# A change to a kernel

A Trainium2 kernel in raw Bass. Each change is traced through the code before it is run; then its result is given, and at the end why.

## The inputs

From the reference program:

~~~python
D_MODEL = 1024
BATCH = 1
SEQ = 512
DEPTH = 2
N_MIXERS = 2
HEAD_DIM = 64
V_DIM = 2 * HEAD_DIM
N_HEADS = D_MODEL // V_DIM
QK_WIDTH = N_HEADS * 2 * HEAD_DIM
V_WIDTH = N_HEADS * V_DIM
ROT_DIM = HEAD_DIM // 4
ROPE_THETA = 500000.0
Q_BLOCK = 128
CONV_WIDTH = 3
CONV_DIM = D_MODEL
D_FF = 4 * D_MODEL
EPS = 1e-6
N_ATTN = (DEPTH + 1) // 2
N_CONV = DEPTH // 2
N_A_LAYERS = DEPTH // 2
N_B_LAYERS = DEPTH - N_A_LAYERS
DN_ALPHA = (2 * DEPTH) ** 0.25
DN_BETA = (8 * DEPTH) ** -0.25
SSD_EXPAND = 2
SSD_D_INNER = SSD_EXPAND * D_MODEL
SSD_HEAD_DIM = 64
SSD_N_HEADS = SSD_D_INNER // SSD_HEAD_DIM
SSD_N_GROUPS = 8
SSD_HEADS_PER_GROUP = SSD_N_HEADS // SSD_N_GROUPS
SSD_D_STATE = 128
SSD_CONV = 4
SSD_CHUNK = 128
SSD_GN = SSD_N_GROUPS * SSD_D_STATE
SSD_CONV_DIM = SSD_D_INNER + 2 * SSD_GN
SSD_IN_DIM = 2 * SSD_D_INNER + 2 * SSD_GN + SSD_N_HEADS
SSD_DT_MIN = 0.001
SSD_DT_MAX = 0.1
MLA_N_HEADS = D_MODEL // 128
MLA_Q_RANK = 384
MLA_KV_RANK = 256
MLA_NOPE = 128
def setup_inputs(seed=0):
    out = dict(first_inputs(seed))
    for name, value in second_inputs(seed + 1).items():
        if name != "x":
            out[name + "_2"] = value
    return out
def setup_inputs(seed=0):
    import zlib
    import numpy as np
    out = dict(_drawn_inputs(seed))
    spreads = {}
    factors = {'attn_lambda_q2': 8.0,
     'norm_mlp_post': 3.092,
     'ssd_conv_b_2': 8.0,
     'ssd_D_2': 8.0,
     'ssd_norm_g_2': 8.0,
     'kv_norm_g_2': 8.0,
     'kv_up_k_2': 3.083,
     'q_down_proj_2': 2.676,
     'q_norm_g_2': 8.0,
     'q_up_proj_2': 2.731,
     'ffn_conv_b_2': 6.678}
    for name, (base, spread) in spreads.items():
        noise = np.random.default_rng([zlib.crc32(name.encode()), seed]).standard_normal(out[name].shape)
        drawn = base * np.exp(spread * noise) if base else spread * noise
        out[name] = __import__('jax').numpy.asarray(drawn.astype(out[name].dtype))
    for name, factor in factors.items():
        out[name] = (out[name] * factor).astype(out[name].dtype)
    return out
~~~

## The kernel

This version passes the check below. Parts that the changes do not touch are left out, as marked.

~~~python
import math
from contextlib import ExitStack, contextmanager
import numpy as np
import concourse.bass as bass
from concourse import mybir
F32 = mybir.dt.float32
F32R = mybir.dt.float32r
I32 = mybir.dt.int32
ACT = mybir.ActivationFunctionType
ALU = mybir.AluOpType
AX_X = mybir.AxisListType.X
P = 128
T = 512
TB = T // P
D = 1024
DT_ = D // P
# ... lines 17 to 19 left out
RING = 6
LEAD = 4
TABLES = RING - 1
SLAB = 1024
# ... lines 24 to 37 left out
FFN_HALVES = (10, 12)
MLA_NOPE, MLA_ROPE = 128, 64
# ... lines 40 to 43 left out
TRI = {0: (0, 0), 1: (1, 0), 2: (2, 0), 3: (1, 384)}
TRI_W = (512, 512, 256)
def vector_columns():
    at, n = {}, 0
# ... lines 48 to 51 left out
        at[name] = n
# ... lines 53 to 55 left out
    at, n = {}, 0
    for name, k in (("ident", P), ("ones", P), ("rot", P), ("rot2", P), ("mask", P), ("sel", HPG * P),
                    ("cos", T), ("sin", T), ("gmask", GROUPS)):
        at[name] = n
# ... lines 60 to 63 left out
        self.name, self.iters, self.slabs, self.ring = name, iters, slabs, ring
        self.first = None
# ... lines 66 to 72 left out
        self.slot, self.k, self.width, self.source, self.use, self.freed = slot, k, width, source, use, freed
def loop(eng, n, start=0):
    return range(start, n)
SECTIONS = ("attention", "mlp 0", "conv", "mlp 1", "ssd", "ffn 0", "mla", "ffn 1")
def program(nc, a, out, sections=SECTIONS):
# ... lines 78 to 80 left out
    def sb(name, shape, dt=F32):
        return ctx.enter_context(nc.sbuf_tensor(name, shape, dt))
    xT = sb("xT", [P, DT_, T])
# ... lines 84 to 86 left out
    wl = nc.alloc_sbuf_tensor_at("wl", [P, RING, SLAB], F32R, offset=stg_offset)
    wh = sb("wh", [P, RING, SLAB], F32R)
    hh = sb("hh", [P, DT_, T], F32R)
    hl = sb("hl", [P, DT_, T], F32R)
    bh = sb("bh", [P, 16, T], F32R)
    bl = sb("bl", [P, 16, T], F32R)
# ... lines 93 to 97 left out
    tmp = sb("tmp", [P, 6, T])
# ... lines 99 to 103 left out
    ps = ctx.enter_context(nc.psum_tensor("ps", [P, 8, T], F32))
    ident, ones = con[:, C["ident"]:C["ident"] + P], con[:, C["ones"]:C["ones"] + P]
    rot, rot2 = con[:, C["rot"]:C["rot"] + P], con[:, C["rot2"]:C["rot2"] + P]
    ident_r, mask_r = cr[:, 0:P], cr[:, P:2 * P]
# ... lines 108 to 115 left out
    lam2 = sm[:, 61:63]
    half_mean, shift_left, shift_sq, shift_scaled = (ln[:, 4 * k:4 * k + 4] for k in range(4))
    def new(name):
        return ctx.enter_context(nc.semaphore(name))
    class s:
# ... lines 121 to 123 left out
        multiplied = new("multiplied")
# ... lines 125 to 136 left out
        cross_bc = new("cross_bc")
        acc_sq = new("acc_sq")
        half_sum = new("half_sum")
# ... lines 140 to 146 stand in the diff
        stat_used = new("stat_used")
        var_done = new("var_done")
# ... lines 149 to 154 left out
        h_lo = new("h_lo")
# ... lines 156 to 173 left out
        lam_sum = new("lam_sum")
        lam_exp = new("lam_exp")
        lam_done = new("lam_done")
# ... lines 177 to 183 stand in the diff
        v_hi = new("v_hi")
        v_lo = new("v_lo")
        scores_done = new("scores_done")
# ... lines 187 to 199 left out
        o_norm = new("o_norm")
# ... lines 201 to 282 left out
    stream = []
    def stage(name, iters, slabs, ring=RING):
        stream.append(Stage(name, iters, slabs, ring))
        return stream[-1]
    def square_stage(name, w, m_tiles, per, kparts, col0=0, krow0=0):
        slabs = []
# ... lines 289 to 349 left out
    slabs = []
    last_in, uses = [None] * RING, [0] * RING
    tables_read = None
    for st in stream:
        st.first = len(slabs)
        if st.name == "ssd out":
            tables_read = st.first
        for i in range(st.iters):
            for k, width, source in st.slabs:
                slot = min(range(st.ring), key=lambda x: -1 if last_in[x] is None else last_in[x])
# ... lines 360 to 366 left out
        for slab in slabs[first:end]:
# ... lines 368 to 371 left out
    class Split:
        def __init__(self):
            self.hi_next = self.lo_next = 0
        def hi(self, act, end):
            while self.hi_next < min(end, len(slabs)):
                slab = slabs[self.hi_next]
                act.wait_ge(s.landed[slab.slot], 16 * slab.use + 16)
                w = slice(0, slab.k * slab.width)
                act.activation(wh[:, slab.slot, w], stg[:, slab.slot, w], ACT.Copy).then_inc(s.hi_done, 1)
                self.hi_next += 1
        def lo(self, pool, end):
            while self.lo_next < min(end, len(slabs)):
                slab = slabs[self.lo_next]
# ... lines 385 to 389 left out
    split = Split()
    def lead(st):
        return LEAD - RING + st.ring
    def hi_after(act, st, pos, i):
        split.hi(act, st.at(pos, i) + 1 + lead(st))
# ... lines 395 to 400 left out
    def product(pe, po, lh, ll, rh, rl, start, stop):
        pe.matmul(po, lh, rh, start=start, stop=False)
        pe.matmul(po, lh, rl, start=False, stop=False)
        return pe.matmul(po, ll, rh, start=False, stop=stop)
    def multiply(pe, st, pos, i, po, xh, xl, x0, col0=0, m=P, first=True, last=True, signal=True, ready=None):
        slab = slabs[st.at(pos, i)]
        slot, k, width = slab.slot, slab.k, slab.width
# ... lines 408 to 432 left out
    class Dense:
        def __init__(self, st, xh, xl, parts, ready, kind, gather=None, from_parts=False, tail=0):
# ... lines 435 to 460 left out
        def together(self, pe):
            for n in range(self.early):
                pe.wait_ge(s.lo_done, self.st.at(n, 0) + 1)
            for j in range(DT_):
                self.ready(pe, j)
                for n in range(self.early):
                    slab = slabs[self.st.at(n, 0)]
# ... lines 468 to 575 left out
        def shifted_gpsimd(self, pool):
            def low(n):
                lo_after(pool, self.st, (n % self.tiles + 1) * self.parts - 1, n // self.tiles)
            def more(k, n):
# ... lines 580 to 596 left out
        def evict(self, dve, n, po, cols=slice(0, T)):
# ... lines 598 to 605 left out
        def vector(self, dve):
# ... lines 607 to 611 left out
            for j, i, t in self.order():
                wait_product(dve, st, (t + 1) * self.parts - 1, i)
                m, po = tile(acc, j), ps[:, self.bank_of(j), :]
# ... lines 615 to 620 left out
                else:
                    self.evict(dve, j, po).then_inc(s.acc_done, 1)
# ... lines 623 to 631 left out
        def done(self, eng, j):
            eng.wait_ge(s.acc_done, SEED + self.before + j + 1)
    tiles_before = [0]
    hidden_before = [0]
    class Up:
# ... lines 637 to 645 left out
        def tensor(self, pe):
            for i in loop(pe, self.st.iters, int(self.norm)):
                for t in range(4):
                    pe.wait_ge(s.bank_free, 4 * i + (SEED + self.before + t - 3))
                    multiply(pe, self.st, t, i, ps[:, t, :], hh, hl, 0)
# ... lines 651 to 656 stand in the diff
        def scalar(self, act):
            for i in loop(act, self.st.iters):
                for t in range(4):
# ... lines 660 to 662 left out
                    hi_after(act, self.st, t, i)
# ... lines 664 to 666 left out
                    act.activation(tile(bh, 4 * i + t), tmp[:, 2 + t % 2, :], ACT.Copy).then_inc(s.hid_hi, 1)
        def vector(self, dve):
            for i in loop(dve, self.st.iters):
                for t in range(4):
# ... lines 671 to 674 left out
                    dve.tensor_tensor(tile(bl, 4 * i + t), tmp[:, 2 + t % 2, :],
                                      tile(bh, 4 * i + t).bitcast(F32), ALU.subtract).then_inc(s.hid_lo, 1)
# ... lines 677 to 689 left out
    class Reduction:
# ... lines 691 to 693 left out
        def __init__(self, n, width, eps, bank, bank_in=7):
# ... lines 695 to 728 left out
        def spread(self, pe):
            pe.wait_ge(s.diag_done, self.r + 1)
            pe.matmul(ps[:, self.bank, :], ones, diag[:], start=True, stop=True).then_inc(s.bc_done, 1)
# ... lines 732 to 747 left out
    class Deferred:
# ... lines 749 to 778 left out
        def ready(self, pe, k):
            pe.wait_ge(s.h_lo, self.h + k + 1)
    class DeferredSpread:
# ... lines 782 to 785 left out
        def ready(self, pe, k):
            pe.wait_ge(s.h_lo, self.h + k + 1)
    class Plain:
# ... lines 789 to 791 left out
        def ready(self, pe, k):
            pe.wait_ge(s.h_lo, self.h + k + 1)
    class PreNorm:
# ... lines 795 to 802 left out
        def scalar(self, act):
            split.hi(act, 1)
            act.wait_ge(s.vec_in, 16)
            for j in range(DT_):
                x_loaded(act, j)
                act.activation(hh[:, j, :], xT[:, j, :], ACT.Copy, scale=self.g(j)).then_inc(s.h_hi, 1)
                if j % 4 == 3:
                    split.hi(act, 2 + j // 4)
# ... lines 811 to 816 stand in the diff
            for j in range(DT_):
                dve.wait_ge(s.h_hi, self.h + j + 1)
                dve.scalar_tensor_tensor(hl[:, j, :], xT[:, j, :], self.g(j), hh[:, j, :].bitcast(F32), ALU.mult,
                                         ALU.subtract).then_inc(s.h_lo, 1)
# ... lines 821 to 824 left out
        def stat(self, pe):
            pe.wait_ge(s.const_r, 2)
            pe.wait_ge(s.sq_sum, SEED + self.g0 + DT_ + 1)
            for b in range(TB):
                end = pe.matmul(ps[:, self.BANK, b:b + 1], gather[:, b * P:(b + 1) * P], ones[:, 0:1], start=b == 0,
                                stop=True, skip_group_check=True)
# ... lines 831 to 834 left out
        def spread(self, pe):
            pe.wait_ge(s.cross_rstd, self.v0["cross_rstd"] + 1)
            for b in range(TB):
                end = pe.transpose(ps[:, self.BANK, b * P:(b + 1) * P], rstd4[:, b:b + 1].to_broadcast([P, P]), ident)
            end.then_inc(s.cross_bc, 1)
# ... lines 840 to 852 left out
    class Crossing:
# ... lines 854 to 873 left out
        def tail_products(self, pe, half):
            d = self.dense
            st, cols = d.st, half_columns(half)
            for n in self.tail:
                i, t = n // d.tiles, n % d.tiles
                po = ps[:, self.bank[half, n], cols]
                self.bank_free(pe, half, n)
                x0 = 0
                for q in range(d.parts):
                    pos = t * d.parts + q
                    slab = slabs[st.at(pos, i)]
                    pe.wait_ge(s.lo_done, st.at(pos, i) + 1)
                    for j in range(slab.k):
                        w = slice(j * slab.width, (j + 1) * slab.width)
                        end = product(pe, po, wh[:, slab.slot, w], wl[:, slab.slot, w], d.xh[:, x0 + j, cols],
                                      d.xl[:, x0 + j, cols], x0 + j == 0, q == d.parts - 1 and j == slab.k - 1)
                        if j == slab.k - 1:
                            if half == 1:
                                end.then_inc(s.multiplied, 1)
                            elif q == d.parts - 1:
                                end.then_inc(s.tail_mm, 1)
                        yield
                    x0 += slab.k
        def bank_free(self, pe, half, n):
            d = self.dense
            if half == 1 or d.parts == 1:
# ... lines 900 to 902 left out
        def head_products(self, pe, half):
            parts = self.next.head(pe)
            cols = half_columns(half)
# ... lines 906 to 921 stand in the diff
            for n, _ in enumerate(self.tail_products(pe, 1)):
                if n == self.STAT:
                    self.stat(pe, 0)
                if n == self.SPREAD:
                    self.spread(pe, 0)
            pe.wait_ge(s.acc_done, SEED + self.dense.before + self.dense.full)
            if not self.next:
                self.stat(pe, 1)
                self.spread(pe, 1)
                return
            for half in range(2):
                for j in self.head_products(pe, half):
                    if half == 0 and j == 1:
                        self.stat(pe, 1)
                    if half == 0 and j == 4:
                        self.spread(pe, 1)
# ... lines 938 to 1025 left out
        def done(self, eng, j, half=1):
            eng.wait_ge(s.x_new, self.x + half * DT_ + j + 1)
    class SquareCrossing(Crossing):
        squares = gather
        def __init__(self, gain, layer, dense, then, factor=None):
# ... lines 1031 to 1041 left out
        def spread(self, pe, half):
            bank = self.bank[half, DT_ - 1]
            pe.wait_ge(s.cross_rstd, self.r0 + half + 1)
            for b in (2 * half, 2 * half + 1):
                end = pe.transpose(ps[:, bank, b * P:(b + 1) * P], rstd4[:, b:b + 1].to_broadcast([P, P]), ident)
            end.then_inc(s.cross_bc, 1)
# ... lines 1048 to 1070 left out
        def first(self, dve, half, j):
# ... lines 1072 to 1082 left out
    class LayerCrossing(Crossing):
# ... lines 1084 to 1111 left out
        def spread(self, pe, half):
            bank = self.bank[half, DT_ - 1]
            pe.wait_ge(s.ln_small, self.l0 + 3 * half + 3)
            for src, at in ((rstd4, half), (shift_scaled, 1 - half)):
                for b in range(2):
                    c = 2 * half + b
                    end = pe.transpose(ps[:, bank, at * T // 2 + b * P:at * T // 2 + (b + 1) * P],
                                       src[:, c:c + 1].to_broadcast([P, P]), ident)
            end.then_inc(s.cross_bc, 1)
        def source(self, j):
            return xT[:, j, :]
        def high(self, act, half, j):
# ... lines 1124 to 1126 left out
            if self.next:
                act.activation(hh[:, j, cols], acc[:, j, cols], ACT.Identity, bias=b, scale=g).then_inc(s.h_hi, 1)
            act.activation(xT[:, j, cols], acc[:, j, cols], ACT.Identity, bias=b, scale=g).then_inc(s.x_new, 1)
# ... lines 1130 to 1132 left out
        def variance(self, dve, half):
# ... lines 1134 to 1141 left out
            dve.scalar_tensor_tensor(stat4[:, b], ps[:, bank, n0 + 2:n0 + 4], 1.0 / D, shift_sq[:, b], ALU.mult,
                                     ALU.subtract).then_inc(s.cross_var, 1)
        def scaled(self, dve, half):
            b = slice(2 * half, 2 * half + 2)
            dve.wait_ge(s.cross_rstd, self.r0 + half + 1)
            dve.tensor_tensor(shift_scaled[:, b], shift_left[:, b], rstd4[:, b], ALU.mult).then_inc(s.ln_small, 1)
        def first(self, dve, half, j):
# ... lines 1149 to 1153 left out
        def second(self, dve, half, j):
            cols, k = half_columns(half), half * DT_ + j
            m = acc[:, j, cols]
            dve.wait_ge(s.normed, self.n + 2 * k + 1)
# ... lines 1158 to 1164 stand in the diff
    POFF = {0: 0, 1: 128, 2: 384, 3: 768}
    def attended(eng_transpose, src, done):
        for kt in (0, 1, 3, 2):
            bank, off = TRI[kt]
            for b in range(kt, TB):
                end = eng_transpose(ps[:, bank, off + (b - kt) * P:off + (b - kt + 1) * P],
                                    src[:, POFF[b] + kt * P:POFF[b] + (kt + 1) * P], ident)
# ... lines 1172 to 1179 stand in the diff
            self.st, self.h = st, h
# ... lines 1181 to 1200 stand in the diff
        def values(self, pe, h):
            pe.wait_ge(s.at_lo, 3 * h + 3)
            for b in range(TB):
                for kt in range(b + 1):
                    t, off = TRI[kt]
                    w = slice(off + (b - kt) * P, off + (b - kt + 1) * P)
                    k = slice(kt * P, (kt + 1) * P)
                    end = product(pe, ps[:, 4, b * P:(b + 1) * P], bh[:, self.A_ + t, w], bl[:, self.A_ + t, w],
                                  bh[:, self.V_, k], bl[:, self.V_, k], kt == 0, kt == b)
# ... lines 1210 to 1219 left out
        def out_transposed(self, pe, h, v_head):
            pe.wait_ge(s.v_lo, TB * v_head + TB)
            pe.wait_ge(s.o_norm, h + 1)
# ... lines 1223 to 1225 left out
        def tensor(self, pe):
            for c in range(3):
# ... lines 1228 to 1246 stand in the diff
                    pe.wait_ge(s.ot_lo, h + SEED)
                else:
                    pe.wait_ge(s.v_lo, TB)
                self.project(pe, h + 1, 2)
# ... lines 1251 to 1261 left out
        def exps(self, act, h):
            for n, b in enumerate(ORDER):
                act.wait_ge(s.negmax, 4 * h + MAXED[b])
                for c in range(2):
                    bank, off = SCORE[c, b]
                    w = (b + 1) * P
# ... lines 1268 to 1277 stand in the diff
                act.activation(bh[:, self.A_ + b, 0:TRI_W[b]], ps[:, b, 0:TRI_W[b]], ACT.Copy).then_inc(s.at_hi, 1)
        def out_squares(self, act, h):
            act.wait_ge(s.pv_done, h + 1)
            for b in range(TB):
                act.activation(tmp[:, 5, b * P:(b + 1) * P], ps[:, 4, b * P:(b + 1) * P], ACT.Square,
# ... lines 1283 to 1291 stand in the diff
            act.wait_ge(s.vt_done, h + 1)
            act.wait_ge(s.cross_rstd, 1)
            for b in range(TB):
                k = slice(b * P, (b + 1) * P)
                act.activation(bh[:, self.V_, k], ps[:, 7, k], ACT.Copy, scale=rstd4[:, b:b + 1]).then_inc(s.v_hi, 1)
        def out_hi(self, act, h):
# ... lines 1298 to 1305 stand in the diff
                self.exps(act, h)
# ... lines 1307 to 1313 stand in the diff
                self.qk_hi(act, h + 1)
                self.raw(act, h + 1, 2)
# ... lines 1316 to 1325 left out
        def softmax(self, dve, h):
            for n, b in enumerate(ORDER):
                for c in range(2):
                    bank, off = SCORE[c, b]
                    dve.wait_ge(s.scores_done, 8 * h + SCORED[b][c])
                    dve.reduce_max(mx[:, 2 * n + c:2 * n + c + 1], ps[:, bank, off:off + (b + 1) * P],
                                   axis=AX_X).then_inc(s.max_done, 1)
# ... lines 1333 to 1347 left out
        def probs_lo(self, dve, h):
            for b in range(3):
                dve.wait_ge(s.at_hi, 3 * h + b + 1)
                w = slice(0, TRI_W[b])
                dve.tensor_tensor(bl[:, self.A_ + b, w], ps[:, b, w], bh[:, self.A_ + b, w].bitcast(F32),
                                  ALU.subtract).then_inc(s.at_lo, 1)
# ... lines 1354 to 1356 left out
        def rope(self, dve, h, c):
            dve.wait_ge(s.rot_done, 2 * h + c + 1)
            dve.tensor_tensor(tmp[:, 3 + c, :], ps[:, 5 + c, :], self.sin, ALU.mult).then_inc(s.rope_done, 1)
            dve.tensor_tensor(tmp[:, c, :], tmp[:, c, :], self.cos, ALU.mult).then_inc(s.rope_done, 1)
            dve.wait_ge(s.rope_done, 6 * h + 3 * c + 2)
            dve.tensor_tensor(tmp[:, c, :], tmp[:, c, :], tmp[:, 3 + c, :], ALU.add).then_inc(s.rope_done, 1)
        def out_scaled(self, dve, h):
            dve.wait_ge(s.o_rstd, h + 1)
            dve.tensor_tensor(tmp[:, 5, :].rearrange("p (b e) -> p b e", b=TB),
                              ps[:, 4, :].rearrange("p (b e) -> p b e", b=TB),
# ... lines 1367 to 1378 stand in the diff
            dve.wait_ge(s.v_hi, TB * h + TB)
            for b in range(TB):
                k = slice(b * P, (b + 1) * P)
                dve.scalar_tensor_tensor(bl[:, self.V_, k], ps[:, 7, k], rstd4[:, b:b + 1],
                                         bh[:, self.V_, k].bitcast(F32), ALU.mult, ALU.subtract).then_inc(s.v_lo, 1)
        def out_lo(self, dve, h):
            dve.wait_ge(s.ot_hi, h + 1)
            dve.scalar_tensor_tensor(tile(bl, h), ps[:, 7, :], subg, tile(bh, h).bitcast(F32),
                                     ALU.mult, ALU.subtract).then_inc(s.ot_lo, 1)
        def vector(self, dve):
            self.rope(dve, 0, 0)
            self.rope(dve, 0, 1)
            self.qk_lo(dve, 0)
            self.v_low(dve, 0)
            def body(h, before):
# ... lines 1394 to 1399 left out
                self.qk_lo(dve, h + 1)
# ... lines 1401 to 1409 left out
            self.out_norm(dve, HEADS - 1)
            self.out_scaled(dve, HEADS - 1)
# ... lines 1412 to 1418 stand in the diff
                    lo_after(pool, self.st, 2, h + 1)
                pool.wait_ge(s.o_var, h + 1)
# ... lines 1421 to 1423 left out
    class ShortConv:
# ... lines 1425 to 1429 left out
        def tensor(self, pe):
            def tiles(i, u):
                for n, read in enumerate((s.c_copied, s.conv_u, s.gated)):
                    pe.wait_ge(read, 2 * i + (SEED + u - 1))
                    multiply(pe, self.st, 3 * u + n, i, ps[:, 3 * u + n, :], hh, hl, 0)
            multiply(pe, self.st, 3, 0, ps[:, 3, :], hh, hl, 0)
            self.h.red.spread(pe)
            for n in (1, 2):
                multiply(pe, self.st, 3 + n, 0, ps[:, 3 + n, :], hh, hl, 0)
            for i in loop(pe, 4, 1):
# ... lines 1440 to 1445 stand in the diff
            for i in loop(act, 4):
                for u in range(2):
                    if i == 0 and u == 0:
                        self.h.red.ready(act)
                        act.activation(self.r, ps[:, 7, :], ACT.Copy).then_inc(s.conv_factor, 1)
                        act.activation(self.r_squared, ps[:, 7, :], ACT.Square).then_inc(s.conv_factor, 1)
                    act.wait_ge(s.conv_u, 2 * i + (SEED + u + 1))
                    act.activation(tmp[:, 3 * u + 2, :], tmp[:, 3 * u + 1, :], ACT.Copy,
                                   scale=v("conv_w", 16 + 2 * i + u)).then_inc(s.conv_scaled, 1)
                    hi_after(act, self.st, 3 * u + 1, i)
                    act.wait_ge(s.gated, 2 * i + (SEED + u + 1))
                    act.activation(tile(bh, 2 * i + u), tmp[:, 3 * u, :], ACT.Copy).then_inc(s.hid_hi, 1)
                    hi_after(act, self.st, 3 * u + 2, i)
        def vector(self, dve):
            self.h.red.vector(dve)
            dve.wait_ge(s.conv_factor, 2)
            for i in loop(dve, 4):
                for u in range(2):
# ... lines 1464 to 1482 left out
                    dve.tensor_tensor(tile(bl, 2 * i + u), t0, tile(bh, 2 * i + u).bitcast(F32),
                                      ALU.subtract).then_inc(s.hid_lo, 1)
# ... lines 1485 to 1487 left out
    class GatedUp:
        def __init__(self, st, layer, tile0, h):
            self.fresh = tile0 == 0
            self.st, self.w0, self.b0, self.h = st, layer * 3 * 2 * FFN_T + tile0, layer * 2 * FFN_T + tile0, h
            self.before = tally("ffn_bank", 4 * st.iters)
            self.n = tally("ffn_tiles", 2 * st.iters)
# ... lines 1494 to 1499 stand in the diff
        def taps(self, n, tap, i, u):
            return v("ffn_w", 2 * i + (self.w0 + tap * 2 * FFN_T + n * FFN_T + u))
        def tensor(self, pe):
            for i in loop(pe, self.st.iters, int(self.fresh)):
                for t in range(4):
                    pe.wait_ge(s.conv_read, 4 * i + (SEED + self.before + t - 3))
                    multiply(pe, self.st, t, i, ps[:, t, :], hh, hl, 0)
        def scalar(self, act):
            for i in loop(act, self.st.iters):
                for u in range(2):
                    act.wait_ge(s.hid_lo, 2 * i + (self.hid + u - 1))
                    for n in range(2):
                        wait_product(act, self.st, 2 * u + n, i)
                        act.activation(tmp[:, 3 * u + n, :], ps[:, 2 * u + n, :], ACT.Identity,
                                       bias=v("ffn_b", 2 * i + (self.b0 + n * FFN_T + u)),
                                       scale=self.taps(n, 2, i, u)).then_inc(s.ffn_scaled, 1)
                        hi_after(act, self.st, 2 * u + n, i)
                    act.wait_ge(s.conv_read, 4 * i + (SEED + self.before + 2 * u + 1))
                    act.activation(tmp[:, 3 * u + 2, :], tmp[:, 3 * u, :], ACT.Tanh, scale=0.5).then_inc(s.ffn_gate, 1)
                    act.wait_ge(s.ffn_hidden, 2 * i + (self.n + u + 1))
                    act.activation(tile(bh, 2 * i + u), tmp[:, 3 * u + 1, :], ACT.Copy).then_inc(s.hid_hi, 1)
        def vector(self, dve):
            for i in loop(dve, self.st.iters):
                for u in range(2):
# ... lines 1524 to 1537 left out
                    dve.tensor_tensor(tile(bl, 2 * i + u), value, tile(bh, 2 * i + u).bitcast(F32),
                                      ALU.subtract).then_inc(s.hid_lo, 1)
        def gpsimd(self, pool):
            lo_stage(pool, self.st)
    class Latents:
# ... lines 1543 to 1549 left out
        def tensor(self, pe):
            for pos in (4, 5):
                multiply(pe, self.st, pos, 0, ps[:, pos, :], hh, hl, 0)
            pe.wait_ge(s.kvq_copied, 4)
            pe.matmul(ps[:, 3, :], rot2[0:64, :], acc[0:64, 2, :], start=True, stop=True).then_inc(s.kr_rot, 1)
# ... lines 1555 to 1560 stand in the diff
            split.hi(act, self.st.end)
            for j in range(2):
                act.wait_ge(s.kvq_copied, j + 1)
                self.kv.square(act, j, acc[:, j, :])
            self.h.done(act, DT_ - 1)
            for n, table in enumerate((self.sin, self.cos)):
# ... lines 1567 to 1572 left out
            for n, (t, put) in enumerate(zip(self.TILES, self.PUT)):
                act.wait_ge(s.kvq_norm, n + 1)
                act.activation(hh[:, put, :], acc[:, t, :], ACT.Copy).then_inc(s.kvq_hi, 1)
            act.activation(hh[64:P, 5, :], acc[64:P, 3, :], ACT.Copy, scale=0.0).then_inc(s.kr_zero, 1)
            act.activation(hl[64:P, 5, :], acc[64:P, 3, :], ACT.Copy, scale=0.0).then_inc(s.kr_zero, 1)
            act.wait_ge(s.kr_done, 3)
            act.activation(hh[0:64, 5, :], acc[0:64, 2, :], ACT.Copy).then_inc(s.kvq_hi, 1)
# ... lines 1580 to 1630 left out
    class LatentAttention:
        QN, QR, KN, V_, A_ = 8, 9, 10, 11, 12
        WHERE = {3: (0, 0), 2: (1, 0), 0: (1, 384), 1: (2, 0)}
        SCORED = {3: 1, 2: 3, 0: 3, 1: 4}
        prob = acc[:, 0:3, :].rearrange("p a t -> p (a t)")
        scale = (MLA_NOPE + MLA_ROPE) ** -0.5
# ... lines 1637 to 1641 left out
        def project_kv(self, pe, h):
            multiply(pe, self.st, 1, h, ps[:, 6, :], hh, hl, 0)
            slab = slabs[self.st.at(2, h)]
            slot, k, width = slab.slot, slab.k, slab.width
# ... lines 1646 to 1653 left out
        def scores(self, pe, h):
            pe.wait_ge(s.m_lo, 3 * h + 3)
            for b in (3, 2, 0, 1):
                bank, off = self.WHERE[b]
                n = (b + 1) * P
                q, po = slice(b * P, n), ps[:, bank, off:off + n]
# ... lines 1660 to 1667 left out
        def values(self, pe, h):
            pe.wait_ge(s.m_v_lo, h + 1)
            pe.wait_ge(s.m_out_lo, h + SEED)
            for kt in range(TB):
                t, off = TRI[kt]
# ... lines 1673 to 1704 left out
        def exps(self, act, h):
            for n, b in enumerate((3, 2, 0, 1)):
                act.wait_ge(s.m_negmax, 4 * h + MAXED[b])
                bank, off = self.WHERE[b]
# ... lines 1709 to 1712 left out
        def raw(self, act, h):
            wait_product(act, self.st, 0, h)
            act.activation(tmp[0:64, 0, :], ps[0:64, 4, :], ACT.Copy).then_inc(s.m_raw, 1)
            act.activation(bh[:, self.QN, :], ps[:, 5, :], ACT.Copy).then_inc(s.m_hi, 1)
# ... lines 1717 to 1756 left out
        def softmax(self, dve, h):
            for n, b in enumerate((3, 2, 0, 1)):
                bank, off = self.WHERE[b]
# ... lines 1760 to 1770 left out
        def low(self, dve, h, n, t, src, rows=P):
# ... lines 1772 to 1819 left out
    CUM = [wh[:, TABLES, 0:T], wh[:, TABLES, T:2 * T], wl[:, TABLES, 256:512]]
    CUM_G = [bh[:, 15, :], bl[:, 15, :], bh[:, 14, 256:512]]
    neg_cum, dt_nat = stg[:, TABLES, 0:P], stg[:, TABLES, P:2 * P]
    exp_a = sm[0:SSD_H, 63:64]
    class StepSizes:
        def __init__(self, st, ssd):
            self.st, self.ssd = st, ssd
# ... lines 1827 to 1832 stand in the diff
        def turn_in(self, pe):
            pe.wait_ge(s.dt_done, 1)
# ... lines 1835 to 1843 left out
        def turn(self, pe):
            pe.wait_ge(s.cum_done, 4)
            for r in range(TB):
                row, off = TRI[r]
                end = pe.transpose(ps[:, 5, r * SSD_H:(r + 1) * SSD_H], xT[0:SSD_H, row, off:off + P],
                                   ident[0:SSD_H, 0:SSD_H])
            end.then_inc(s.cum_t, 1)
        def scalar(self, act):
            hi_after(act, self.st, 0, 0)
            act.activation(exp_a, v("A_log")[0:SSD_H], ACT.Exp).then_inc(s.dt_exp, 1)
        def exponent(self, act):
            act.wait_ge(s.dt_done, 3)
            act.activation(acc[:, 2, 0:P], acc[:, 2, 0:P], ACT.Exp, scale=-1.0).then_inc(s.dt_exp, 1)
# ... lines 1857 to 1882 left out
        def running(self, dve):
# ... lines 1884 to 1888 left out
            for r in range(TB):
                row, off = TRI[r]
# ... lines 1891 to 1906 left out
    class Ssd:
# ... lines 1908 to 1916 left out
        def project(self, pe, i, pos):
            j = i + self.g0
            if pos in (1, 2):
                pe.wait_ge(s.z_silu, 2 * j + (SEED + pos - 2))
            else:
                pe.wait_ge(s.sc_conv, 4 * j + (SEED + max(0, pos - 2)))
            multiply(pe, self.st, pos, i - self.i0, ps[:, pos % 3, :], hh, hl, 0)
        def cb_products(self, pe, i):
# ... lines 1925 to 1927 left out
            for r in (0, 1, 3, 2):
                row, off = TRI[r]
# ... lines 1930 to 1934 left out
        def decays(self, pe, i, k):
# ... lines 1936 to 1941 left out
            for r in (0, 1, 3, 2):
                row, off = TRI[r]
# ... lines 1944 to 1948 left out
        def outputs(self, pe, i, k):
# ... lines 1950 to 1952 left out
            for r in range(TB):
                row, off = TRI[r]
# ... lines 1955 to 2031 left out
        def scaled(self, act, i, n):
# ... lines 2033 to 2038 left out
            act.activation(tmp[:, 1 + 2 * (n % 2), :], ps[:, n % 3, :], ACT.Identity, bias=self.conv_col(i, n, 4),
                           scale=self.conv_col(i, n, 3)).then_inc(s.sc_scaled, 1)
# ... lines 2041 to 2161 left out
        def weights(self, dve, i, k):
# ... lines 2163 to 2165 left out
            for n, r in enumerate((0, 1, 3, 2)):
                row, off = TRI[r]
# ... lines 2168 to 2289 left out
        def gpsimd(self, pool):
            if self.i0 == 0:
                lo_after(pool, self.st, 5, 0)
            for i in range(4):
# ... lines 2294 to 2296 left out
                else:
                    split.lo(pool, self.out.st.first + self.out.st.ring)
# ... lines 2299 to 2304 left out
    class Start:
        def __init__(self, norm):
            self.norm = norm
        def sync(self, sp):
# ... lines 2309 to 2315 stand in the diff
            x_pair(1)
            load_slabs(sp, 1, 2)
            x_pair(2)
            x_pair(3)
            load_slabs(sp, 2, 3)
            sp.dma_start(con[:], a["consts"][:, 0:C["mask"]]).then_inc(s.const_in, 16)
            sp.dma_start(acc[:, 0:2, :].rearrange("p a t -> p (a t)")[:, 0:P + HPG * P],
                         a["consts"][:, C["mask"]:C["cos"]]).then_inc(s.const_in, 16)
            sp.dma_start(cb[:, 0:2, :].rearrange("p a t -> p (a t)"),
# ... lines 2325 to 2331 stand in the diff
            self.norm.vector(dve)
            dve.wait_ge(s.const_in, 9 * 16)
            dve.tensor_copy(ident_r, ident).then_inc(s.const_r, 1)
            dve.tensor_copy(cr[:, P:], acc[:, 0:2, :].rearrange("p a t -> p (a t)")[:, 0:P + HPG * P])\
# ... lines 2336 to 2345 stand in the diff
            dve.wait_ge(s.lam_exp, 1)
            dve.scalar_tensor_tensor(lam, lam2[:, 1:2], -LAMBDA_INIT, lam2[:, 0:1],
                                     ALU.add, ALU.subtract).then_inc(s.lam_done, 1)
            dve.wait_ge(s.lam_done, 3)
# ... lines 2350 to 2371 stand in the diff
        def sync(self, sp):
            for half in range(2):
                cols = half_columns(half)
                for j in range(DT_):
                    self.waits(sp, j, half)
                    sp.dma_start(out[j * P:(j + 1) * P, cols], xT[:, j, cols]).then_inc(s.out_done, 16)
            sp.wait_ge(s.out_done, 16 * 2 * DT_)
# ... lines 2379 to 2383 left out
    for n, section in enumerate(sections):
# ... lines 2385 to 2405 left out
        elif section.startswith("mlp"):
            layer = int(section[-1])
            norm = h
            for half in range(2):
                up, down = st_mlp[layer, half]
                hid = hidden_before[0]
                first = add(Up(up, h, norm=half == 0))
# ... lines 2413 to 2418 left out
        elif section.startswith("ffn"):
            layer = int(section[-1])
            for half in range(2):
                up, down = st_ffn[layer, half]
                hid = hidden_before[0]
                first = add(GatedUp(up, layer, half * FFN_HALVES[0], h))
# ... lines 2425 to 2477 left out
def packed_vectors(x):
    at, n = vector_columns()
    rows = np.zeros((n, P), np.float32)
# ... lines 2481 to 2508 left out
    at, n = constant_columns()
# ... lines 2510 to 2526 left out
        for row in range(64):
# ... lines 2528 to 2534 left out
        for half in range(2):
# ... lines 2536 to 2540 left out
        for row in range(64):
# ... lines 2542 to 2560 left out
~~~

## The check

Each version is built for the chip and then run in the instruction-level simulator with its race detector on. The run must end, and the outputs must be finite and agree with the reference within bounds. A version can fail by a data race, a semaphore race, a deadlock, NaN or inf, wrong values, a read of memory that it has not written, or a refusal by the build. The simulator fills memory that was never written with NaN and refuses most reads of bytes that still belong to an earlier tile. The race detector takes semaphore waits and drains, with what follows from them, as order. Queue order serves between TensorE's matmuls and transposes, except in the row-tile case below; on another engine it does not order a compute instruction's write after an earlier compute instruction's read, whatever the distance. It also counts as data races, when nothing orders them, two engines on one PSUM bank and 32-partition quadrant, reads included; two matmuls from different row tiles of one tiling mode into one bank and quadrant; and two Pool instructions in which different Q7 cores both read or both write the same 16 partitions, the cores being counted from each operand's start partition. A wait on an engine's compute instruction covers its earlier compute instructions. Most reads of SBUF or PSUM bytes last written under another tensor's name are refused, padding included.

## Change 1, to the kernel above

~~~diff
--- before.py
+++ after.py
@@ -140,7 +140,7 @@
         factor_done = new("factor_done")
         bank_free = new("bank_free")
         const_in = new("const_in")
-        x_in = [new(f"x_in{k}") for k in range(2)]
+        x_in = [new(f"x_in{k}") for k in range(DT_ // 2)]
         vec_in = new("vec_in")
         const_r = new("const_r")
         stat_in = new("stat_in")
@@ -177,7 +177,6 @@
         raw_done = new("raw_done")
         rot_done = new("rot_done")
         rope_done = new("rope_done")
-        q_zero = new("q_zero")
         qk_hi = new("qk_hi")
         qk_lo = new("qk_lo")
         vt_done = new("vt_done")
@@ -651,6 +650,7 @@
                     if self.norm and (i, t) == (3, 1):
                         self.h.stat(pe)
         ahead, more, sums = 4, 2, False
+        first = 4
         def head(self, pe):
             pe.wait_ge(s.bank_free, SEED + self.before)
             return [(self.st.at(t, 0), ps[:, t, :]) for t in range(4)]
@@ -811,6 +811,7 @@
             for j in range(DT_):
                 act.wait_ge(s.sq_sum, SEED + self.g0 + j)
                 act.activation(tmp[:, 4 + j % 2, :], xT[:, j, :], ACT.Square).then_inc(s.acc_sq, 1)
+            split.hi(act, 4)
         def vector(self, dve):
             dve.memset(gather, EPS * D / P).then_inc(s.sq_sum, 1)
             dve.wait_ge(s.vec_in, 16)
@@ -906,16 +907,19 @@
             if half == 0:
                 for k, _ in parts:
                     pe.wait_ge(s.lo_done, k + 1)
-            for j in range(DT_):
-                pe.wait_ge(s.h_lo, self.then.h + half * DT_ + j + 1)
-                for k, po in parts:
-                    slab = slabs[k]
-                    w = slice(j * slab.width, j * slab.width + po.shape[0])
-                    end = product(pe, po[:, cols], wh[:, slab.slot, w], wl[:, slab.slot, w], hh[:, j, cols],
-                                  hl[:, j, cols], j == 0, j == DT_ - 1)
-                    if half == 1 and j == DT_ - 1:
-                        end.then_inc(s.multiplied, 1)
-                yield j
+            first = self.next.first if half == 1 else len(parts)
+            for some in (parts[:first], parts[first:]):
+                for j in range(DT_ if some else 0):
+                    pe.wait_ge(s.h_lo, self.then.h + half * DT_ + j + 1)
+                    for k, po in some:
+                        slab = slabs[k]
+                        w = slice(j * slab.width, j * slab.width + po.shape[0])
+                        end = product(pe, po[:, cols], wh[:, slab.slot, w], wl[:, slab.slot, w], hh[:, j, cols],
+                                      hl[:, j, cols], j == 0, j == DT_ - 1)
+                        if half == 1 and j == DT_ - 1:
+                            end.then_inc(s.multiplied, 1)
+                    if some[0] is parts[0]:
+                        yield j
         def tensor(self, pe):
             for _ in self.tail_products(pe, 0):
                 pass
@@ -1158,7 +1162,8 @@
             dve.tensor_tensor(m, m, ps[:, self.bank[half, DT_ - 1], half_columns(1 - half)],
                               ALU.subtract).then_inc(s.normed, 1)
     ORDER = (3, 2, 0, 1)
-    SCORED = {3: (1, 2), 2: (6, 6), 0: (6, 6), 1: (8, 8)}
+    SCORED = {3: (1, 2), 2: (8, 8), 0: (8, 8), 1: (8, 8)}
+    SCORE_PAIRS = (((0, 3), (1, 3)), ((0, 2), (1, 2)), ((0, 1), (1, 0)), ((1, 1), (0, 0)))
     MAXED = {3: 1, 2: 3, 0: 3, 1: 4}
     SCORE = {(c, 3): (c, 0) for c in range(2)} | {(c, 2): (2 + c, 0) for c in range(2)}
     SCORE |= {(c, 0): (2 + c, 384) for c in range(2)} | {(c, 1): (4, 256 * c) for c in range(2)}
@@ -1172,8 +1177,7 @@
             if kt != 1:
                 end.then_inc(done, 1)
     class DiffAttention:
-        V_, K_, A_ = 8, 10, 11
-        Q_ = (9, 14)
+        V_, Q_, K_, A_ = 8, 9, 10, 11
         cos, sin = cb[:, 0, :], cb[:, 1, :]
         prob = [acc[:, 2:5, :].rearrange("p a t -> p (a t)"), acc[:, 5:8, :].rearrange("p a t -> p (a t)")]
         def __init__(self, st, h):
@@ -1181,20 +1185,23 @@
         def project(self, pe, h, c):
             multiply(pe, self.st, c, h, ps[:, 5 + c, :], hh, hl, 0)
         def scores(self, pe, h):
-            pe.wait_ge(s.qk_lo, 3 * h + 3)
-            if h == 0:
-                pe.wait_ge(s.q_zero, 4)
-            for b in ORDER:
-                for c in range(2):
+            pe.wait_ge(s.qk_lo, 2 * h + 2)
+            for n, pair in enumerate(SCORE_PAIRS):
+                if n == 2 and h > 0:
+                    pe.wait_ge(s.o_norm, h)
+                for q, k in ((bh, bh), (bh, bl), (bl, bh)):
+                    for c, b in pair:
+                        bank, off = SCORE[c, b]
+                        rows = slice(64 * c, 64 * c + 64)
+                        pe.matmul(ps[:, bank, off:off + (b + 1) * P], q[rows, self.Q_, b * P:(b + 1) * P],
+                                  k[rows, self.K_, 0:(b + 1) * P], start=q is bh and k is bh, stop=False,
+                                  skip_group_check=True)
+                if n == 0:
+                    continue
+                for c, b in (SCORE_PAIRS[0] if n == 1 else ()) + pair:
                     bank, off = SCORE[c, b]
-                    n, q0 = (b + 1) * P, b * P
-                    if (c, b) == (0, 1) and h > 0:
-                        pe.wait_ge(s.o_norm, h)
-                    product(pe, ps[:, bank, off:off + n],
-                            bh[:, self.Q_[c], q0:q0 + P], bl[:, self.Q_[c], q0:q0 + P],
-                            bh[:, self.K_, 0:n], bl[:, self.K_, 0:n], True, False)
-                    pe.matmul(ps[:, bank, off + n - P:off + n], ident_r, mask_r,
-                              start=False, stop=True).then_inc(s.scores_done, 1)
+                    pe.matmul(ps[:, bank, off + b * P:off + (b + 1) * P], ident_r, mask_r, start=False, stop=True,
+                              skip_group_check=True).then_inc(s.scores_done, 1)
         def probs_turned(self, pe, h):
             pe.wait_ge(s.combined, 4 * h + 4)
             attended(pe.transpose, self.prob[0], s.at_done)
@@ -1228,19 +1235,18 @@
                 multiply(pe, self.st, c, 0, ps[:, 5 + c, :], hh, hl, 0,
                          ready=(lambda j: self.h.ready(pe, j), None,
                                 lambda j: self.h.stat(pe) if j == 5 else None)[c])
+            self.h.spread(pe)
             self.turn(pe, 0)
             self.turn_v(pe, 0)
-            self.h.spread(pe)
-            for c in range(2):
-                pe.wait_ge(s.rope_done, 3 * c + 1)
-                self.project(pe, 1, c)
+            pe.wait_ge(s.rope_done, 1)
+            self.project(pe, 1, 0)
             pe.wait_ge(s.lam_done, 3)
             def body(h, before):
                 self.scores(pe, h)
                 if before:
                     self.out_transposed(pe, h - 1, h)
                     self.project(pe, h + 1, 0)
-                    self.project(pe, h + 1, 1)
+                self.project(pe, h + 1, 1)
                 self.probs_turned(pe, h)
                 self.turn(pe, h + 1)
                 if before:
@@ -1268,10 +1274,11 @@
                     act.activation(self.prob[c][:, POFF[b]:POFF[b] + w], ps[:, bank, off:off + w], ACT.Exp,
                                    bias=nm[:, 2 * n + c:2 * n + c + 1], scale=64 ** -0.5,
                                    accum_out=den[:, 2 * n + c:2 * n + c + 1]).then_inc(s.exp_done, 1)
-        def raw(self, act, h, c):
+        def raw(self, act, h, c, more=True):
             wait_product(act, self.st, c, h)
             act.activation(tmp[:, c, :], ps[:, 5 + c, :], ACT.Copy).then_inc(s.raw_done, 1)
-            hi_after(act, self.st, c, h)
+            if more:
+                hi_after(act, self.st, c, h)
         def probs_hi(self, act, h):
             for b in range(3):
                 act.wait_ge(s.at_done, 3 * h + b + 1)
@@ -1283,9 +1290,7 @@
                                accum_out=oss[:, b:b + 1]).then_inc(s.o_sq, 1)
         def qk_hi(self, act, h):
             act.wait_ge(s.rope_done, 6 * h + 3)
-            for c in range(2):
-                rows = slice(64 * c, 64 * c + 64)
-                act.activation(bh[rows, self.Q_[c], :], tmp[rows, 0, :], ACT.Copy).then_inc(s.qk_hi, 1)
+            act.activation(bh[:, self.Q_, :], tmp[:, 0, :], ACT.Copy).then_inc(s.qk_hi, 1)
             act.wait_ge(s.rope_done, 6 * h + 6)
             act.activation(bh[:, self.K_, :], tmp[:, 1, :], ACT.Copy).then_inc(s.qk_hi, 1)
         def v_hi(self, act, h):
@@ -1298,8 +1303,13 @@
             act.wait_ge(s.ot_done, h + 1)
             act.activation(tile(bh, h), ps[:, 7, :], ACT.Copy, scale=subg).then_inc(s.ot_hi, 1)
         def scalar(self, act):
-            for c in range(3):
-                self.raw(act, 0, c)
+            self.raw(act, 0, 0, False)
+            self.raw(act, 0, 1, False)
+            split.hi(act, 5)
+            self.raw(act, 0, 2, False)
+            act.wait_ge(s.lam_sum, 4)
+            act.activation(lam2, lam2, ACT.Exp).then_inc(s.lam_exp, 1)
+            hi_after(act, self.st, 2, 0)
             self.qk_hi(act, 0)
             self.v_hi(act, 0)
             def body(h, before):
@@ -1307,7 +1317,7 @@
                 if before:
                     self.out_hi(act, h - 1)
                 else:
-                    act.wait_ge(s.qk_lo, 3)
+                    act.wait_ge(s.qk_lo, 2)
                 self.raw(act, h + 1, 0)
                 self.raw(act, h + 1, 1)
                 self.probs_hi(act, h)
@@ -1367,12 +1377,10 @@
                               orstd.rearrange("p (b a) -> p b a", a=1).to_broadcast([P, TB, P]),
                               ALU.mult).then_inc(s.o_norm, 1)
         def qk_lo(self, dve, h):
-            for c in range(2):
-                rows = slice(64 * c, 64 * c + 64)
-                dve.wait_ge(s.qk_hi, 3 * h + c + 1)
-                dve.tensor_tensor(bl[rows, self.Q_[c], :], tmp[rows, 0, :], bh[rows, self.Q_[c], :].bitcast(F32),
-                                  ALU.subtract).then_inc(s.qk_lo, 1)
-            dve.wait_ge(s.qk_hi, 3 * h + 3)
+            dve.wait_ge(s.qk_hi, 2 * h + 1)
+            dve.tensor_tensor(bl[:, self.Q_, :], tmp[:, 0, :], bh[:, self.Q_, :].bitcast(F32),
+                              ALU.subtract).then_inc(s.qk_lo, 1)
+            dve.wait_ge(s.qk_hi, 2 * h + 2)
             dve.tensor_tensor(bl[:, self.K_, :], tmp[:, 1, :], bh[:, self.K_, :].bitcast(F32),
                               ALU.subtract).then_inc(s.qk_lo, 1)
         def v_low(self, dve, h):
@@ -1412,7 +1420,7 @@
             self.out_lo(dve, HEADS - 1)
         def gpsimd(self, pool):
             split.lo(pool, 5)
-            pool.wait_ge(s.qk_lo, 3)
+            pool.wait_ge(s.qk_lo, 2)
             lo_after(pool, self.st, 2, 0)
             for h in loop(pool, HEADS):
                 if h < HEADS - 1:
@@ -1440,6 +1448,7 @@
                 tiles(i, 0)
                 tiles(i, 1)
         ahead, more, sums = 4, 2, True
+        first = 3
         def head(self, pe):
             return [(self.st.at(n, 0), ps[:, n, :]) for n in range(3)]
         def scalar(self, act):
@@ -1494,6 +1503,7 @@
             self.hid = hidden_before[0]
             hidden_before[0] += 2 * st.iters
         ahead, more, sums = 4, 2, False
+        first = 4
         def head(self, pe):
             pe.wait_ge(s.conv_read, SEED + self.before)
             return [(self.st.at(t, 0), ps[:, t, :]) for t in range(4)]
@@ -1555,6 +1565,7 @@
             self.kv.tensor(pe)
             self.q.tensor(pe)
         ahead, more, sums = 4, 2, False
+        first = 4
         def head(self, pe):
             return [(self.st.at(pos, 0), ps[0:MLA_ROPE if pos == 2 else P, pos, :]) for pos in range(4)]
         def scalar(self, act):
@@ -1827,6 +1838,7 @@
         def tensor(self, pe):
             pass
         ahead, more, sums = 4, 1, False
+        first = 2
         def head(self, pe):
             return [(self.st.at(0, 0), ps[0:SSD_H, 3, :])] + [(self.ssd.at(n, 0), ps[:, n, :]) for n in range(3)]
         LINKS = 18
@@ -2309,7 +2321,7 @@
             def x_pair(k):
                 sp.dma_start(xT[:, 2 * k:2 * k + 2, :],
                              a["xT"][2 * k * P:(2 * k + 2) * P, :].rearrange("(k p) t -> p k t", p=P))\
-                    .then_inc(s.x_in[k // 2], 16)
+                    .then_inc(s.x_in[k], 16)
             load_slabs(sp, 0, 1)
             sp.dma_start(vec[:], a["vecs"]).then_inc(s.vec_in, 16)
             x_pair(0)
@@ -2325,7 +2337,7 @@
                          a["consts"][:, C["cos"]:C["cos"] + 2 * T]).then_inc(s.const_in, 16)
             sp.dma_start(gmask[:], a["consts"][:, C["gmask"]:C["gmask"] + GROUPS]).then_inc(s.const_in, 16)
             for n, x in enumerate(("attn_lambda_q1", "attn_lambda_k1", "attn_lambda_q2", "attn_lambda_k2")):
-                sp.dma_start(tmp[:, n, 0:64], a[x].to_broadcast([P, 64])).then_inc(s.const_in, 16)
+                sp.dma_start(tmp[:, 3, 64 * n:64 * n + 64], a[x].to_broadcast([P, 64])).then_inc(s.const_in, 16)
             sp.dma_start(positions[:], a["positions_2"].to_broadcast([64, T])).then_inc(s.const_in, 16)
         def vector(self, dve):
             dve.memset(half4, -0.5)
@@ -2336,10 +2348,10 @@
                 .then_inc(s.const_r, 1)
             self.norm.variance(dve)
             for n in range(2):
-                dve.tensor_tensor(tmp[:, 2 * n, 0:64], tmp[:, 2 * n, 0:64], tmp[:, 2 * n + 1, 0:64],
-                                  ALU.mult).then_inc(s.lam_sum, 1)
+                q, k = (tmp[:, 3, 64 * m:64 * m + 64] for m in (2 * n, 2 * n + 1))
+                dve.tensor_tensor(q, q, k, ALU.mult).then_inc(s.lam_sum, 1)
                 dve.wait_ge(s.lam_sum, 2 * n + 1)
-                dve.reduce_sum(lam2[:, n:n + 1], tmp[:, 2 * n, 0:64], axis=AX_X).then_inc(s.lam_sum, 1)
+                dve.reduce_sum(lam2[:, n:n + 1], q, axis=AX_X).then_inc(s.lam_sum, 1)
             dve.tensor_scalar(vec[:, V["ssd_w"]:V["ssd_b"] + 32], vec[:, V["ssd_w"]:V["ssd_b"] + 32], 0.5, None,
                               ALU.mult).then_inc(s.lam_done, 1)
             dve.tensor_scalar(subg, v("subln"), 1.0 - LAMBDA_INIT, None, ALU.mult).then_inc(s.lam_done, 1)
@@ -2350,22 +2362,13 @@
             self.norm.tables(dve)
         def scalar(self, act):
             self.norm.scalar(act)
-            for c in range(2):
-                other = slice(64 - 64 * c, 128 - 64 * c)
-                act.activation(bh[other, DiffAttention.Q_[c], :], xT[other, 0, :], ACT.Copy,
-                               scale=0.0).then_inc(s.q_zero, 1)
-                act.activation(bl[other, DiffAttention.Q_[c], :], xT[other, 0, :], ACT.Copy,
-                               scale=0.0).then_inc(s.q_zero, 1)
-            act.wait_ge(s.lam_sum, 4)
-            act.activation(lam2, lam2, ACT.Exp).then_inc(s.lam_exp, 1)
-            split.hi(act, lead(stream[0]))
         def tensor(self, pe):
             pass
         def gpsimd(self, pool):
             self.norm.gpsimd(pool)
             split.lo(pool, lead(stream[0]))
     def x_loaded(eng, j):
-        eng.wait_ge(s.x_in[j // 4], 32)
+        eng.wait_ge(s.x_in[j // 2], 16)
     class Finish:
         def __init__(self, waits):
             self.waits = waits
~~~

### Trace

1. Diff hunks in order.
 - `x_in` becomes 4 semaphores; `q_zero` goes.
 - `first = 4` in `Up`.
 - `split.hi(act, 4)` ends `PreNorm.scalar`.
 - `head_products` splits its parts in half 1.
 - `SCORED` and `SCORE_PAIRS`; `Q_` becomes tile 9 alone.
 - `scores` uses 64-row operands, banks 0-4, with the masks moved.
 - In `DiffAttention.tensor`, the spread precedes the turns, and `project(1,1)` enters the body.
 - `raw` gets `more`; `qk_hi` and `qk_lo` make 2 increments per head.
 - The `lam_exp` activation moves after the third `raw`.
 - `first` is 3, 4, 4, 2 in the other heads.
 - Lambda loads and sums move to `tmp[:, 3]`; `x_loaded` waits 16 on `x_in[j // 2]`.

2. x loads. `x_pair(k)` increments `x_in[k]` by 16 once and carries rows 2k, 2k+1. Tile j=0 waits `x_in[0]`, j=5 waits `x_in[2]`, j=7 waits `x_in[3]`. Each semaphore has one DMA, and the full 16 means landed, as the Trainium skill says in "DMA: Bandwidth & Descriptors". Counts agree.

3. Early splits. The prenorm reaches `hi(3)` at j=7, then `hi(4)`. Pool's `split.lo(pool, lead(stream[0]))` then finds slabs 0-3. `scalar` does `raw` 0 and 1, `hi(5)`, `raw` 2, the exponential, then `hi_after(2,0)` = 2+1+4 = 7. Slab 6 reuses the first slab's slot. Its `wh` readers are PE (slab 0's product, waited by `raw(0,0)`) and Pool's low part, which that product itself waited for. Safe.

4. Can the moved exponential deadlock? DVE waits `lam_exp` 1 before `tables`. ACT reaches it after products 0, 1, 2 and `lam_sum` 4. PE computes product 2 with the stat inside at j=5; the stat needs `const_r` 2 and `sq_sum`, both ahead of DVE's variance. DVE reaches `lam_sum` 4 without any `raw`. PE then waits in `spread` for `cross_rstd`, which needs the stat only as far as the printed lines show. No cycle there. The old order had PE in `turn` first; its new place makes `cross_bc` earlier. The bank of that spread is in a left-out line, but `stat` writes it in the middle of a product open in bank 7, after banks 5 and 6 are filled and before they are read, so the passing code needs it outside 5-7. The turns do not meet it.

5. Lambda in `tmp[:, 3, 0:256]`. `raw` now writes tmp 0-2 while lambdas may be landing, in disjoint columns. Squares use tmp 4 and 5. The products overwrite `q` (0:64, then 128:192), and the reduce waits 1, then 3. `rope(0,0)` overwrites tmp 3 on DVE after DVE's own reads. Is that ordered? DVE waits `lam_exp` 1, which follows ACT's wait on `lam_sum` 4, hence the last reduce. That wait closes it. `const_in` still totals 4+4+1 = 9 DMAs.

6. Projection of head 1. `project(1,0)` writes bank 5 after `rope_done` 1, DVE's read of bank 5; ACT's read preceded the turn. `project(1,1)` writes bank 6 in body 0 after `scores(0)`, which waited `qk_lo` 2, hence `rope_done` 6. Slabs 3 and 4 are in `split.lo(5)`. Product order stays 3, 4. Middle trip h=3: both projections follow the scores, as before.

7. Counts of `qk_hi`/`qk_lo`. Per head, Q gives 2h+1 and K gives 2h+2. `scores` waits 2h+2, ACT and Pool wait 2 at head 0. For h>0, `raw(h+1,0)` overwrites tmp 0 after `out_hi`'s `ot_done`, which PE issues after scores(h). Covered. Tile 9's other half needs no zeros, because every score matmul takes the 64 rows of one c; all 128 rows are written by the full copy.

8. `scores` semaphores. n=0 signals nothing. n=1: (0,3)=1, (1,3)=2, (0,2)=3, (1,2)=4. n=2: (0,1)=5, (1,0)=6. n=3: (1,1)=7, (0,0)=8. `SCORED[3]` = (1,2) matches banks 0 and 1, which PE does not touch again. Bank 2 is written until 8 and bank 3 until 6, so 8 for b=2, 0, 1 avoids a DVE read beside a PE write.

9. Does 8 for b=2 block on `o_norm`? PE waits `o_norm` h before n=2. Formerly only the seventh and eighth signals needed it. `softmax` takes no flag for a previous head, and b=1 already needed 8, so a scaling placed after all of softmax would have hung before. Only a call inside the softmax loop could fail; the body lines are left out, and no printed line shows one.

10. Accumulation bits. "PSUM — Partial Sum Buffer" says a start clears the whole bank's bits on its quadrants. Bank 4: (0,1) gets three products and its mask at n=2, then (1,1) starts at n=3. Bank 2: (0,2) is masked at n=1, (0,0) starts at n=3. Bank 3: (1,2) is masked at n=1, (1,0) starts at n=2. Each group is finished before the next start. The mask columns `off + b*P` equal the old `off + n - P`. Three products per group remain, only the first with start.

11. Row tiles. c=0 is row tile 0, c=1 is row tile 64. Within pair 0 the banks are 0/1; pair 1: 2/3; pair 2: 4/3; pair 3: 4/2. Banks 2 and 3 each see one row tile only. Bank 4 sees row 0 (pair 2) then row 64 (pair 3). Is that a race? Between them stand two full 128-row mask matmuls, one into bank 4 over all quadrants. They are of another tiling mode and use both row groups, so queue order runs tile 0 → mask → tile 64. Adjacent pairs 1 and 2: row 0 in banks 2 then 4, row 64 in 3 then 3. No shared bank across tiles.

12. `head_products`. Half 0: `first = len(parts)`, unchanged. Half 1 with `first` 4 or 3: the second slice is empty and runs no loop. Step sizes: parts 0-1 run j=0..7 and signal at 7, then parts 2-3, without yields; order of `multiplied` is unchanged. Banks 3, 0 then 1, 2 differ, so an early reader does not collide. All five heads define `first`.

13. Forecast. Counts, bits and bank sharing all close. The riskiest new access is (1,1) from row tile 64 into bank 4 after (0,1) from row tile 0; the intervening mask matmuls `ident_r, mask_r` into bank 4 close it. The left-out softmax body is a smaller remaining doubt. A pass is expected.

Verdict before the run: it passes the check (chance of passing: 82 in 100).

### Result

The version failed with a data race.

~~~text
PsumBankConflict: PSUM bank conflict (core 0): PE WRITE(ps) and the earlier PE WRITE(ps) both use PSUM bank 4, partitions 0-31, and nothing orders them: the earlier instruction is PE instruction #131 and engine PE is only synchronized with PE instructions through #82. PSUM collision: two Tensor Engine matmuls from different row tiles (stationary operands at SBUF partitions 0 and 64, tiling mode 64x128) write the same PSUM bank quadrant (partitions 0-127 and 0-127) without ordering. The PE array runs different row tiles of one tiling mode concurrently; on trn2 this is NRT error 1004 (PSUM_COLLISION) at 4 or more fp32 columns per matmul and silently wrong sums at 1-2 columns.
Prior Instruction I-10753 :  PE Matmult out=[dt.float32@ps_set+2048:[[4096, 128], [1, 256]]] in=[dt.float32r@bh_set+5120:[[8192, 64], [1, 256]], dt.float32r@bl_set+4736:[[8192, 64], [1, 128]]] start_tensor_calc=False stop_tensor_calc=False tile_size=(64, 128) tile_position=(0, 0) 
Current Instruction I-10757 :  PE Matmult out=[dt.float32@ps_set+2304:[[4096, 128], [1, 256]]] in=[dt.float32r@bh_set+529408:[[8192, 64], [1, 256]], dt.float32r@bh_set+529024:[[8192, 64], [1, 128]]] start_tensor_calc=True stop_tensor_calc=False tile_size=(64, 128) tile_position=(64, 0) 
~~~

## Trying a fix

The message sets PE's third product of `(0, 1)` (I-10753, columns 0-255 of bank 4, position (0, 0)) against the first of `(1, 1)` (I-10757, columns 256-511, position (64, 0)). `SCORE_PAIRS` puts them in pairs 2 and 3. The new `rows` slice sets this off by giving each `c` its own row tile. Step 11 took the mask matmuls between them as order, but no wait counts #131; PE is synchronized only through #82. The scores fill all five banks, 1280 columns per `c`, so one bank must hold both. A repair can supply a wait before pair 3. Pair 2's masks raise `scores_done` to 8h+6 and cover `(0, 1)`. For the next head, `o_norm` already orders `(0, 1)` after this `(1, 1)`; banks 2 and 3 each keep one row tile.

~~~diff
--- before.py
+++ after.py
@@ -1190,4 +1190,6 @@
                 if n == 2 and h > 0:
                     pe.wait_ge(s.o_norm, h)
+                if n == 3:
+                    pe.wait_ge(s.scores_done, 8 * h + 6)
                 for q, k in ((bh, bh), (bh, bl), (bl, bh)):
                     for c, b in pair:
~~~

Pair 1 signals four times and pair 2 twice, so `scores_done` reaches 8h+6 from instructions PE has already issued: the wait cannot deadlock, and the last two increments come after it. The wait covers every product of `(0, 1)` and its mask. No count or bank changes. The remaining risk is a fault that this one hid, in the left-out softmax body or in later heads; the printed counts close, so a pass is more likely. Chance of passing: 85 in 100.

The patched version passed the check.

The run confirms that the wait before pair 3 closes the race on bank 4; the patched version was not run on a chip. The patch cures the fault with a real completion wait. It also waits for the `(1, 0)` mask, though `8 * h + 5` would already cover `(0, 1)`. That `o_norm` orders the next head rests partly on left-out lines.

## Why change 1 failed

The rule that decides the case is in the check's text: queue order serves between TensorE's matmuls and transposes, except between two matmuls from different row tiles of one tiling mode into one bank and quadrant. The full-array mask matmuls in between are not taken as order. The kernel before the change read all 128 partitions, with the other half of each Q tile zeroed under `q_zero`, so its score products used no separate row tiles.

For a chip, "PSUM — Partial Sum Buffer" reports error 1004 or wrong sums for such writes when they overlap. Whether two full-array matmuls in between keep them apart was not run.

The trace in hindsight. Step 11 found the exact pair, "Bank 4 sees row 0 (pair 2) then row 64 (pair 3)", and then closed it wrongly. It said the masks "use both row groups, so queue order runs tile 0 → mask → tile 64". That chained queue order through a third instruction, although the stated check excludes queue order across row tiles of one tiling mode in one bank and quadrant and there counts only waits and drains with what follows from them. Step 13 repeated the closure.

The diff's `scores` shows the lack: its only waits are `qk_lo` at the top and `o_norm` at `n == 2`, and the latter is skipped for h = 0. For h > 0 it precedes the `(0, 1)` products, so it cannot cover them either. The patched version puts a wait on PE's own `scores_done` at that gap.

The recounts in steps 8 and 10 hold. They settle the signals and the accumulation bits, not row-tile order.

To carry over. When full-height matmul operands become 64-row halves, list the row tile of every write to each PSUM bank and 32-partition quadrant, and for each pair from different row tiles of one tiling mode look for a semaphore wait or a drain that orders them, directly or through what follows from it; matmuls of another shape issued in between do not count as order for the checker.
